# Transformer block with gated mixing, cross-attention to a memory and SiLU feed-forward

A Trainium2 kernel in raw Bass, and a series of changes to it. Each change is traced through the code, then its result is given.

Weights arrive as numbered panels in the two slots of `raw`, loaded by the sync engine once `lo_ready` shows that a slot's previous panel has been consumed. For each panel scalar writes a rounded high part to `wh` and raises `hi_ready`, and vector writes the remainder to `wl` and raises `lo_ready`. Tensor waits for `lo_ready`, accumulates three matmuls per product in eight PSUM banks and raises `panel_done`, which lets scalar reuse the slot. Scalar and vector move finished banks to SBUF, also as high and low parts, while gpsimd computes squares, sums and inverse square roots. Counting semaphores order the engines, and most loops are unrolled, so each wait names an absolute count.

## The inputs

The reference program's inputs, by name, type and shape:

~~~text
x: float32 [1, 512, 1024]
mem: float32 [1, 256, 1024]
g_mix: float32 [1, 1024]
w_in: float32 [1, 1024, 6144]
b_gate: float32 [1, 3, 1024]
a_ln_g: float32 [1, 512]
a_ln_b: float32 [1, 512]
a_ws: float32 [1, 4, 128, 128]
a_bs: float32 [1, 4, 128]
b_conv: float32 [1, 3, 512]
c_wg: float32 [1, 4, 128, 128]
c_scale: float32 [1, 512]
w_branch_a: float32 [1, 512, 1024]
w_branch_b: float32 [1, 512, 1024]
w_branch_c: float32 [1, 512, 1024]
w_o: float32 [1, 1024, 1024]
g_xattn: float32 [1, 1024]
g_mem: float32 [1, 1024]
w_xq: float32 [1, 1024, 1024]
w_xkv: float32 [1, 1024, 2048]
w_xo: float32 [1, 1024, 1024]
g_ffn: float32 [1, 1024]
w_ffn_in: float32 [1, 1024, 5632]
w_ffn_out: float32 [1, 2816, 1024]
g_final: float32 [1024]
~~~

## The kernel

This version passes the check below. Parts that the changes do not touch are left out, as marked.

~~~python
from contextlib import ExitStack
import numpy as np
import concourse.bass as bass
from concourse import mybir
F32 = mybir.dt.float32
F32R = mybir.dt.float32r
ACT = mybir.ActivationFunctionType
ALU = mybir.AluOpType
AX_X = mybir.AxisListType.X
P = 128
D = 1024
S = 512
M = 256
CHUNK = 128
HEADS = 4
HD = D // HEADS
HID = 2816
BW = 512
KT = D // P
TT = S // P
MT = M // P
BT = BW // P
HT = HID // P
EPS = 1e-6
PANEL = 2048
SLOTS = 2
PAD = 16
# ... lines 28 to 41 left out
PANELS = FO0 + HT // 2
C_MEM, C_MIX, C_X, C_FFN = 0, 8, 16, 24
C_BG = 32
C_SC = C_BG + 24
C_CV = C_SC + 4
C_BS = C_CV + 12
C_INV = C_BS + 4
COLS = C_INV + 4 * PAD
def build(nc, weights, x_in, mem_in, cols_in, sgu_in, wg_in, ln_g_in, ln_b_in, gf_in, out):
    base = -(-nc.sbuf_base // 32) * 32
    def at(name, kib, shape, dt=F32):
        return nc.alloc_sbuf_tensor_at(name, [P] + shape, dt, offset=base + int(kib * 1024))
# ... lines 54 to 56 left out
    X = at("X", 48, [KT, S])
# ... lines 58 to 117 left out
    RM = 0
    VM = 4
    SU, SS, MU, VR, RS = 8, 12, 16, 20, 24
    MX, NB, SUM, REC = 28, 32, 36, 40
    FS, FV, FR = 44, 52, 56
    XV, XR, QV, QR, GV, GR = 60, 64, 68, 72, 76, 80
    with ExitStack() as ctx:
        bank = [ctx.enter_context(nc.psum_tensor(f"bank{i}", [P, S], F32)) for i in range(8)]
        def sem(name):
            return ctx.enter_context(nc.semaphore(name))
        landed = [sem(f"landed{i}") for i in range(SLOTS)]
        hi_ready, lo_ready = sem("hi_ready"), sem("lo_ready")
        panel_done = sem("panel_done")
        mem_here, x_here, cols_here = sem("mem_here"), sem("x_here"), sem("cols_here")
        ln_here, ws_here, wg_here, gf_here = sem("ln_here"), sem("ws_here"), sem("wg_here"), sem("gf_here")
        const_ready = sem("const_ready")
        pool_step, dve_step, act_step = sem("pool_step"), sem("dve_step"), sem("act_step")
        memh_ready, meml_ready = sem("memh_ready"), sem("meml_ready")
        acc_m_ready, sums_m, var_m_ready, rstd_m_ready, spread_m, spread_m_read = (
            sem(n) for n in ("acc_m_ready", "sums_m", "var_m_ready", "rstd_m_ready", "spread_m", "spread_m_read"))
        acc_x_ready, sums_x, var_x_ready, rstd_x_ready, spread_x = (
            sem(n) for n in ("acc_x_ready", "sums_x", "var_x_ready", "rstd_x_ready", "spread_x"))
        xs_ready, hh_ready, hl_ready = sem("xs_ready"), sem("hh_ready"), sem("hl_ready")
# ... lines 141 to 164 left out
            sem(n) for n in ("gate_even", "up_even", "g_scaled", "u_scaled", "silu_ready", "u_prod", "hidh_ready", "hidl_ready"))
        fo_tile, f_sq, f_var, f_rstd, f_out, stored = (sem(n) for n in ("fo_tile", "f_sq", "f_var", "f_rstd", "f_out", "stored"))
        block = ctx.enter_context(nc.Block())
        def col(i):
            return cols[:, i:i + 1]
        def small(i, n=1):
            return sm[:, i:i + n]
        @block.sync
        def _(sp):
            sp.dma_start(memr[:], mem_in).then_inc(mem_here, 16)
            for n in range(SLOTS):
                sp.dma_start(raw[:, n, :], weights[n]).then_inc(landed[n], 16)
            sp.dma_start(X[:], x_in).then_inc(x_here, 16)
            with sp.Fori(1, PANELS // 2) as i:
                for s in range(SLOTS):
                    sp.wait_ge(lo_ready, 2 * i + (s - 1))
                    sp.dma_start(raw[:, s, :], weights[2 * i + s]).then_inc(landed[s], 16)
            sp.wait_ge(lo_ready, PANELS - 2)
            sp.dma_start(raw[:, 0, :], weights[PANELS - 1]).then_inc(landed[0], 16)
            for t in range(TT):
                sp.wait_ge(f_out, 2 * t + 2)
                sp.dma_start(out[t * P:(t + 1) * P, :], outb[:, t, :]).then_inc(stored, 16)
            sp.wait_ge(stored, 16 * TT)
        @block.gpsimd
        def _(pool):
            steps = [0]
            def chain(ins):
                steps[0] += 1
                ins.then_inc(pool_step, 1)
                pool.wait_ge(pool_step, steps[0])
            pool.dma_start(cols[:], cols_in).then_inc(cols_here, 16)
            pool.dma_start(ln_g[:], ln_g_in.to_broadcast([P, BW])).then_inc(ln_here, 16)
            pool.dma_start(ln_b[:], ln_b_in.to_broadcast([P, BW])).then_inc(ln_here, 16)
            pool.dma_start(wsr[:], sgu_in).then_inc(ws_here, 16)
            chain(nc.gpsimd.memset(ident[:], 0.0))
            nc.gpsimd.memset(ones[:], 1.0).then_inc(const_ready, 1)
            nc.gpsimd.memset(cst[:], -0.5).then_inc(const_ready, 1)
            nc.gpsimd.affine_select(out=ident[:], in_=ident[:], compare_op=ALU.not_equal, fill=1.0, base=0,
                                    pattern=[[-1, P]], channel_multiplier=1).then_inc(const_ready, 1)
            pool.wait_ge(const_ready, 3)
            def rsqrt(dst, src, n):
                return nc.gpsimd.tensor_tensor(dst, src, cst[:].to_broadcast([P, n]), ALU.pow)
            def fold(buf, n, last):
                while n > last:
                    n //= 2
                    chain(nc.gpsimd.tensor_tensor(buf[:, 0:n], buf[:, 0:n], buf[:, n:2 * n], ALU.add))
            pool.wait_ge(mem_here, 16)
            chain(nc.gpsimd.tensor_tensor(sq[:], memr[:].rearrange("p k m -> p (k m)"),
                                          memr[:].rearrange("p k m -> p (k m)"), ALU.mult))
            fold(sq, PANEL, 2 * M)
            chain(nc.gpsimd.tensor_tensor(acc_m[:], sq[:, 0:M], sq[:, M:2 * M], ALU.add))
            nc.gpsimd.tensor_copy(acc_m[:], acc_m[:]).then_inc(acc_m_ready, 1)
            pool.wait_ge(acc_m_ready, 1)
            pool.wait_ge(var_m_ready, 1)
            rsqrt(small(RM, MT), small(VM, MT), MT).then_inc(rstd_m_ready, 1)
            pool.wait_ge(x_here, 16)
            for half in range(2):
                xv = X[:, 4 * half:4 * half + 4, :].rearrange("p k s -> p (k s)")
# ... lines 223 to 226 left out
                else:
                    chain(nc.gpsimd.tensor_tensor(sq[:, 0:S], sq[:, 0:S], sq[:, S:2 * S], ALU.add))
                    nc.gpsimd.tensor_tensor(acc_x[:], acc_x[:], sq[:, 0:S], ALU.add).then_inc(acc_x_ready, 1)
            pool.wait_ge(var_x_ready, 1)
            rsqrt(small(XR, TT), small(XV, TT), TT).then_inc(rstd_x_ready, 1)
            pool.wait_ge(ws_here, 16)
            for g in range(4):
                nc.gpsimd.affine_select(out=wsr[:, g, :], in_=wsr[:, g, :], compare_op=ALU.is_ge, fill=0.0, base=0,
                                        pattern=[[1, CHUNK]], channel_multiplier=-1).then_inc(ws_masked, 1)
            for t in range(TT):
                pool.wait_ge(sv_var, t + 1)
                rsqrt(small(RS + t), small(VR + t), 1).then_inc(sv_rstd, 1)
            pool.wait_ge(mixed, 4)
            pool.dma_start(wgr[:], wg_in).then_inc(wg_here, 16)
            def sum_squares(ready, done):
                for k in range(KT):
                    pool.wait_ge(ready, k + 1)
                    dst = acc2 if k == 0 else sqt
                    ins = nc.gpsimd.tensor_tensor(dst[:], X[:, k, :], X[:, k, :], ALU.mult)
                    chain(ins)
                    if k:
                        ins = nc.gpsimd.tensor_tensor(acc2[:], acc2[:], sqt[:], ALU.add)
                        if k < KT - 1:
                            chain(ins)
                        else:
                            ins.then_inc(done, 1)
            sum_squares(x2_ready, acc_2)
            pool.wait_ge(var_2, 1)
            rsqrt(small(QR, TT), small(QV, TT), TT).then_inc(rstd_2, 1)
            sum_squares(x3_ready, acc_3)
            pool.wait_ge(acc_3, 1)
            pool.dma_start(gf[:], gf_in.to_broadcast([P, D])).then_inc(gf_here, 16)
            pool.wait_ge(var_3, 1)
            rsqrt(small(GR, TT), small(GV, TT), TT).then_inc(rstd_3, 1)
            for t in range(TT):
                pool.wait_ge(f_var, t + 1)
                rsqrt(small(FR + t), small(FV + t), 1).then_inc(f_rstd, 1)
        @block.scalar
        def _(act):
            copy = lambda o, i, **kw: nc.scalar.activation(o, i, ACT.Copy, **kw)
            def split_hi(n):
                act.wait_ge(landed[n % SLOTS], 16 * (n // SLOTS + 1))
                if n >= SLOTS:
                    act.wait_ge(panel_done, n - SLOTS + 1)
                copy(wh[:, n % SLOTS, :], raw[:, n % SLOTS, :]).then_inc(hi_ready, 1)
            act.wait_ge(mem_here, 16)
            act.wait_ge(cols_here, 16)
            for k in range(KT):
                copy(memh[:, k, :], memr[:, k, :], scale=col(C_MEM + k)).then_inc(memh_ready, 1)
            split_hi(0)
            split_hi(K0 + 1)
            split_hi(K0 + 2)
            for n in range(4):
                if n:
                    split_hi(K0 + n + 2)
                act.wait_ge(k_scaled, n + 1)
                copy(kh[:, 2 * n:2 * n + 2, :], bank[n][:].rearrange("p (t m) -> p t m", t=2)).then_inc(kh_ready, 1)
            act.wait_ge(rstd_m_ready, 1)
            for half in range(2):
                if half == 0:
                    split_hi(V0 + 2)
                else:
                    split_hi(V0 + 4)
                for mt in range(MT):
                    b = (6 if half == 0 else 4) + mt
                    if mt == 0:
                        act.wait_ge(v_even, half + 1)
                    else:
                        act.wait_ge(panel_done, V0 + 2 * half + 2)
                    copy(vh[:, mt, half * S:(half + 1) * S], bank[b][:], scale=small(RM + mt)).then_inc(vh_ready, 1)
                if half == 0:
                    split_hi(V0 + 3)
                    for k in range(KT):
                        act.wait_ge(xs_ready, k + 1)
                        copy(hh[:, k, :], xs[:, k % 4, :], scale=col(C_MIX + k)).then_inc(hh_ready, 1)
            split_hi(SV0 + 1)
            split_hi(SV0 + 2)
            for t in range(TT):
                if t < TT - 1:
                    act.wait_ge(sv_tile, t + 1)
                else:
                    act.wait_ge(panel_done, SV0 + 2)
                nc.scalar.activation(vg[:, t, :], bank[t][:], ACT.Gelu, accum_out=small(SU + t)).then_inc(sv_gelu, 1)
            act.wait_ge(ws_masked, 4)
            copy(wsh[:], wsr[:]).then_inc(wsh_ready, 1)
            split_hi(SU0 + 1)
            for t in range(TT):
                act.wait_ge(sv_centred, t + 1)
                nc.scalar.activation(svh[:, t, :], vg[:, t, :], ACT.Square, accum_out=small(SS + t)).then_inc(sv_squared, 1)
            for t in range(TT):
                act.wait_ge(sv_normed, t + 1)
                copy(svh[:, t, :], vg[:, t, :]).then_inc(svh_ready, 1)
            split_hi(SU0 + 2)
            for t in range(TT):
# ... lines 321 to 326 left out
            for n in range(2):
                split_hi(GC0 + n + 1)
                for t in range(2):
                    act.wait_ge(gc_even if t == 0 else panel_done, n + 1 if t == 0 else GC0 + n + 1)
                    copy(cv[:, 2 * n + t, :], bank[2 * n + t][:]).then_inc(gc_ready, 1)
            split_hi(XI0 + 1)
            split_hi(XI0 + 2)
            for g in range(BT):
                act.wait_ge(a_fm, g + 1)
                copy(acth[:, g, :], bank[4 + g][:]).then_inc(acth_ready, 1)
            for n in range(2):
                split_hi(PC0 + n + 1)
                for t in range(2):
                    act.wait_ge(pc_even if t == 0 else panel_done, n + 1 if t == 0 else PC0 + n + 1)
                    if n == 0 and t == 0:
                        act.wait_ge(pad_ready, 2)
                    copy(zp[:, 2 * n + t, PAD:PAD + S], bank[2 * n + t][:]).then_inc(zp_ready, 1)
            def pool_hi(g):
                act.wait_ge(pooled, g + 1)
                copy(acth[:, 2 * BT + g, :], zp[:, g, PAD:PAD + S]).then_inc(poolh_ready, 1)
            for n in range(2):
                split_hi(GB0 + n + 1)
                if n == 0:
                    act.wait_ge(wg_here, 16)
                    copy(wgh[:], wgr[:]).then_inc(wgh_ready, 1)
                for g in ((0, 1, 2), (3,))[n]:
                    pool_hi(g)
                for t in range(2):
                    i = 2 * n + t
                    act.wait_ge(low_read, i + 1)
                    copy(acth[:, BT + i, :], cv[:, i, :]).then_inc(acth_ready, 1)
            split_hi(GA0 + 1)
            for g in range(4):
# ... lines 360 to 390 left out
            def q_hi(h):
                if h >= 2:
                    act.wait_ge(scores, h - 1)
                for t in range(2):
                    act.wait_ge(q_scaled, 2 * h + t + 1)
                    copy(qh[:, h % 2, t, :], bank[2 * (h % 2) + t][:]).then_inc(qh_ready, 1)
            def exps(h):
                act.wait_ge(max_ready, h + 1)
                if h >= 2:
                    act.wait_ge(probs_t, 2 * (h - 2) + 2)
                for t in range(TT):
                    nc.scalar.activation(pr[:, h % 2, t, :], bank[4 + t // 2][:, (t % 2) * M:(t % 2 + 1) * M], ACT.Exp,
                                         bias=small(NB + t), scale=float(HD) ** -0.5,
                                         accum_out=small(SUM + t)).then_inc(exp_ready, 1)
            def pt_hi(h):
                for mt in range(MT):
                    act.wait_ge(probs_t, 2 * h + mt + 1)
                    if h >= 2:
                        act.wait_ge(heads_out, 2 * (h - 2) + 2)
                    copy(pth[:, h % 2, mt, :], bank[6 + mt][:]).then_inc(pth_ready, 1)
            def o_hi(h):
                for t in range(2):
                    act.wait_ge(heads_out, 2 * h + t + 1)
                    copy(oh[:, 2 * h + t, :], bank[6 + t][:]).then_inc(oh_ready, 1)
            split_hi(Q0 + 1)
            q_hi(0)
# ... lines 417 to 435 left out
            for n in range(4):
                if n:
                    split_hi(XO0 + n + 1)
                for t in range(2):
                    i = 2 * n + t
                    act.wait_ge(x3_ready, i + 1)
                    copy(hh[:, i, :], X[:, i, :], scale=col(C_FFN + i)).then_inc(hh_ready, 1)
            split_hi(FI0 + 1)
            with act.Fori(0, HT // 2) as it:
                for t in range(2):
                    act.wait_ge(g_scaled, it * 2 + (t + 1))
                    nc.scalar.activation(gt[:, t, :], gt[:, t, :], ACT.Silu).then_inc(silu_ready, 1)
                act.wait_ge(landed[0], it * 16 + 16 * ((FI0 + 2) // SLOTS + 1))
                act.wait_ge(panel_done, it * 2 + (FI0 + 1))
                copy(wh[:, 0, :], raw[:, 0, :]).then_inc(hi_ready, 1)
                for t in range(2):
                    act.wait_ge(u_prod, it * 2 + (t + 1))
                    copy(hidh[:, it * 2 + t, :], ut[:, t, :]).then_inc(hidh_ready, 1)
                act.wait_ge(landed[1], it * 16 + 16 * ((FI0 + 3) // SLOTS + 1))
                act.wait_ge(panel_done, it * 2 + (FI0 + 2))
                copy(wh[:, 1, :], raw[:, 1, :]).then_inc(hi_ready, 1)
            for n in range(FO0 + 2, PANELS):
                split_hi(n)
            dump = raw[:].rearrange("p s (q c) -> p (s q) c", c=S)
            for t in range(TT):
# ... lines 461 to 464 left out
                for half in range(2):
                    nc.scalar.activation(dump[:, 2 * t + half, :], bank[(4 + 2 * t + half) % 8][:], ACT.Square,
                                         accum_out=small(FS + 2 * t + half)).then_inc(f_sq, 1)
        @block.vector
        def _(dve):
            V = nc.vector
            steps = [0]
            def chain(ins):
                steps[0] += 1
                ins.then_inc(dve_step, 1)
                dve.wait_ge(dve_step, steps[0])
            def f32(ap):
                return ap.bitcast(F32)
            def lo(dst, v, hi):
                return V.tensor_tensor(dst, v, f32(hi), ALU.subtract)
            def lo_scaled(dst, v, scale, hi):
                return V.scalar_tensor_tensor(out=dst, in0=v, scalar=scale, in1=f32(hi), op0=ALU.mult, op1=ALU.subtract)
            def split_lo(n):
                dve.wait_ge(hi_ready, n + 1)
                lo(wl[:, n % SLOTS, :], raw[:, n % SLOTS, :], wh[:, n % SLOTS, :]).then_inc(lo_ready, 1)
            dve.wait_ge(cols_here, 16)
            for k in range(KT):
                dve.wait_ge(memh_ready, k + 1)
                lo_scaled(meml[:, k, :], memr[:, k, :], col(C_MEM + k), memh[:, k, :]).then_inc(meml_ready, 1)
            split_lo(0)
            split_lo(1)
            dve.wait_ge(sums_m, 1)
            V.tensor_scalar(small(VM, MT), bank[4][:, 0:MT], 1.0 / D, EPS, ALU.mult, ALU.add).then_inc(var_m_ready, 1)
            split_lo(K0 + 2)
            dve.wait_ge(spread_m, 1)
            V.tensor_copy(rstd_m[:], bank[4][:]).then_inc(spread_m_read, 1)
            dve.wait_ge(spread_m_read, 1)
            for n in range(4):
                if n:
                    split_lo(K0 + n + 2)
                dve.wait_ge(panel_done, K0 + n + 1)
                V.tensor_tensor(bank[n][:], bank[n][:], rstd_m[:], ALU.mult).then_inc(k_scaled, 1)
                dve.wait_ge(kh_ready, n + 1)
                lo(kl[:, 2 * n:2 * n + 2, :], bank[n][:].rearrange("p (t m) -> p t m", t=2),
                   kh[:, 2 * n:2 * n + 2, :]).then_inc(kl_ready, 1)
            for half in range(2):
                if half == 0:
                    split_lo(V0 + 2)
                    dve.wait_ge(sums_x, 1)
                    V.tensor_scalar(small(XV, TT), bank[0][:, 0:TT], 1.0 / D, EPS, ALU.mult, ALU.add).then_inc(var_x_ready, 1)
                else:
                    split_lo(V0 + 4)
                for mt in range(MT):
                    b = (6 if half == 0 else 4) + mt
                    dve.wait_ge(vh_ready, 2 * half + mt + 1)
                    cs = slice(half * S, (half + 1) * S)
                    lo_scaled(vl[:, mt, cs], bank[b][:], small(RM + mt), vh[:, mt, cs]).then_inc(vl_ready, 1)
                if half == 0:
                    split_lo(V0 + 3)
                    dve.wait_ge(spread_x, 1)
                    for k in range(KT + 1):
                        if k < KT:
# ... lines 522 to 529 left out
            for t in range(TT):
                dve.wait_ge(sv_gelu, t + 1)
                chain(V.tensor_scalar(small(MU + t), small(SU + t), -1.0 / BW, None, ALU.mult))
                V.tensor_scalar(vg[:, t, :], vg[:, t, :], small(MU + t), None, ALU.add).then_inc(sv_centred, 1)
            dve.wait_ge(wsh_ready, 1)
            lo(wsl[:], wsr[:], wsh[:]).then_inc(wsl_ready, 1)
            split_lo(SU0 + 1)
            dve.wait_ge(ln_here, 32)
            for t in range(TT):
                dve.wait_ge(sv_squared, t + 1)
                V.tensor_scalar(small(VR + t), small(SS + t), 1.0 / BW, EPS, ALU.mult, ALU.add).then_inc(sv_var, 1)
            for t in range(TT):
                dve.wait_ge(sv_rstd, t + 1)
# ... lines 543 to 546 left out
            for t in range(TT):
                dve.wait_ge(svh_ready, t + 1)
                lo(svl[:, t, :], vg[:, t, :], svh[:, t, :]).then_inc(svl_ready, 1)
            split_lo(SU0 + 2)
            split_lo(GC0 + 1)
            split_lo(GC0 + 2)
            for g in range(4):
# ... lines 554 to 556 left out
                V.scalar_tensor_tensor(out=dst, in0=bank[4 + g][:].rearrange("p (c d) -> p c d", c=TT),
                                       scalar=col(C_BS + g), in1=dst, op0=ALU.add, op1=ALU.mult).then_inc(a_tok, 1)
            V.memset(zp[:, :, 0:PAD], 0.0).then_inc(pad_ready, 1)
            for n in range(2):
# ... lines 561 to 573 left out
            for g in range(BT):
                dve.wait_ge(acth_ready, g + 1)
                lo(actl[:, g, :], bank[4 + g][:], acth[:, g, :]).then_inc(actl_ready, 1)
            split_lo(PC0 + 1)
            split_lo(PC0 + 2)
# ... lines 579 to 594 left out
            def pool_lo(g):
                dve.wait_ge(poolh_ready, g + 1)
                lo(actl[:, 2 * BT + g, :], zp[:, g, PAD:PAD + S], acth[:, 2 * BT + g, :]).then_inc(pooll_ready, 1)
# ... lines 598 to 626 left out
            def merged_lo(i):
                dve.wait_ge(mh_ready, i + 1)
                lo(ml[:, i, :], merged[:, i, :], mh[:, i, :]).then_inc(ml_ready, 1)
# ... lines 630 to 652 left out
            def residual_lo(i, gain, first):
                dve.wait_ge(hh_ready, first + i + 1)
                lo_scaled(hl[:, i, :], X[:, i, :], col(gain + i), hh[:, i, :]).then_inc(hl_ready, 1)
# ... lines 656 to 662 left out
            def q_lo(h):
                for t in range(2):
                    b = 2 * (h % 2) + t
                    dve.wait_ge(q_even if t == 0 else panel_done, h + 1 if t == 0 else Q0 + h + 1)
                    V.tensor_tensor(bank[b][:], bank[b][:], rstd_q[:], ALU.mult).then_inc(q_scaled, 1)
                for t in range(2):
                    dve.wait_ge(qh_ready, 2 * h + t + 1)
                    lo(ql[:, h % 2, t, :], bank[2 * (h % 2) + t][:], qh[:, h % 2, t, :]).then_inc(ql_ready, 1)
            def softmax(h):
                dve.wait_ge(scores, h + 1)
                for b in range(2):
                    ins = V.tensor_reduce(small(MX + 2 * b, 2), bank[4 + b][:].rearrange("p (t m) -> p t m", t=2), AX_X, ALU.max)
                    chain(ins)
                V.tensor_scalar(small(NB, TT), small(MX, TT), -float(HD) ** -0.5, None, ALU.mult).then_inc(max_ready, 1)
                dve.wait_ge(exp_ready, TT * (h + 1))
                chain(V.reciprocal(small(REC, TT), small(SUM, TT)))
                for t in range(TT):
                    V.tensor_scalar(pr[:, h % 2, t, :], pr[:, h % 2, t, :], small(REC + t), None, ALU.mult).then_inc(probs, 1)
            def pt_lo(h):
                for mt in range(MT):
                    dve.wait_ge(pth_ready, 2 * h + mt + 1)
                    lo(ptl[:, h % 2, mt, :], bank[6 + mt][:], pth[:, h % 2, mt, :]).then_inc(ptl_ready, 1)
            def o_lo(h):
                for t in range(2):
                    dve.wait_ge(oh_ready, 2 * h + t + 1)
                    lo(ol[:, 2 * h + t, :], bank[6 + t][:], oh[:, 2 * h + t, :]).then_inc(ol_ready, 1)
# ... lines 689 to 722 left out
            dve.wait_ge(sums_3, 1)
            V.tensor_scalar(small(GV, TT), bank[4][:, 0:TT], 1.0 / D, EPS, ALU.mult, ALU.add).then_inc(var_3, 1)
            split_lo(FI0 + 1)
            dve.wait_ge(spread_3, 1)
            V.tensor_copy(rstd_f[:], bank[4][:]).then_inc(spread_3_read, 1)
            dve.wait_ge(spread_3_read, 1)
            with dve.Fori(0, HT // 2) as it:
                for t in range(2):
                    dve.wait_ge(gate_even if t == 0 else panel_done, it * 1 + 1 if t == 0 else it * 2 + (FI0 + 1))
                    V.tensor_tensor(gt[:, t, :], bank[t][:], rstd_f[:], ALU.mult).then_inc(g_scaled, 1)
                dve.wait_ge(hi_ready, it * 2 + (FI0 + 3))
                lo(wl[:, 0, :], raw[:, 0, :], wh[:, 0, :]).then_inc(lo_ready, 1)
                for t in range(2):
                    dve.wait_ge(up_even if t == 0 else panel_done, it * 1 + 1 if t == 0 else it * 2 + (FI0 + 2))
                    V.tensor_tensor(ut[:, t, :], bank[2 + t][:], rstd_f[:], ALU.mult).then_inc(u_scaled, 1)
                    dve.wait_ge(u_scaled, it * 2 + (t + 1))
                    dve.wait_ge(silu_ready, it * 2 + (t + 1))
                    V.tensor_tensor(ut[:, t, :], ut[:, t, :], gt[:, t, :], ALU.mult).then_inc(u_prod, 1)
                    dve.wait_ge(hidh_ready, it * 2 + (t + 1))
                    lo(hidl[:, it * 2 + t, :], ut[:, t, :], hidh[:, it * 2 + t, :]).then_inc(hidl_ready, 1)
                dve.wait_ge(hi_ready, it * 2 + (FI0 + 4))
                lo(wl[:, 1, :], raw[:, 1, :], wh[:, 1, :]).then_inc(lo_ready, 1)
            for n in range(FO0 + 2, PANELS):
                split_lo(n)
            dve.wait_ge(gf_here, 16)
            for t in range(TT):
                dve.wait_ge(f_sq, 2 * t + 2)
                chain(V.tensor_tensor(small(FV + t), small(FS + 2 * t), small(FS + 2 * t + 1), ALU.add))
                V.tensor_scalar(small(FV + t), small(FV + t), 1.0 / D, EPS, ALU.mult, ALU.add).then_inc(f_var, 1)
                dve.wait_ge(f_rstd, t + 1)
                for half in range(2):
                    cs = slice(half * S, (half + 1) * S)
                    V.scalar_tensor_tensor(out=outb[:, t, cs], in0=bank[(4 + 2 * t + half) % 8][:], scalar=small(FR + t),
                                           in1=gf[:, cs], op0=ALU.mult, op1=ALU.mult).then_inc(f_out, 1)
        @block.tensor
        def _(pe):
            def mm3(dst, lh, ll, rh, rl, start, stop):
                nc.tensor.matmul(dst, lh, rh, start=start, stop=False)
                nc.tensor.matmul(dst, lh, rl, start=False, stop=False)
                return nc.tensor.matmul(dst, ll, rh, start=False, stop=stop)
            def fm_tile(dst, slot, t, rh, rl, ks=range(KT), first=0, ready=None, free=None):
                for k in ks:
                    if ready:
                        pe.wait_ge(ready[0], ready[1] + k + 1)
                    c = slice(k * 256 + t * P, k * 256 + (t + 1) * P)
                    ins = mm3(dst, wh[:, slot, c], wl[:, slot, c], rh(k), rl(k), k == 0, k == KT - 1)
                return ins
            def fm_panel(n, rh, rl, even, free, ready=None, width=S):
                pe.wait_ge(lo_ready, n + 1)
                for t in range(2):
                    if free:
                        pe.wait_ge(*free[t])
                    ins = fm_tile(bank[2 * (n % 2) + t][:, 0:width], n % SLOTS, t, rh, rl, ready=ready)
                    ins.then_inc(even if t == 0 else panel_done, 1)
            def tm_pair(n, banks, lhs, even, before=None):
                for half in range(2):
                    pe.wait_ge(lo_ready, n + half + 1)
                    for t, b in enumerate(banks):
                        if half == 0 and before:
                            before(t)
                        for k in range(4):
                            c = slice(k * S, (k + 1) * S)
                            slot = (n + half) % SLOTS
                            ins = mm3(bank[b][:], *lhs(4 * half + k, t), wh[:, slot, c], wl[:, slot, c],
                                      half == 0 and k == 0, half == 1 and k == 3)
                        if t == len(banks) - 1:
                            ins.then_inc(panel_done, 1)
                        elif half == 1:
                            ins.then_inc(even, 1)
            def sum_columns(dst, acc, tiles):
                for t in range(tiles):
                    ins = nc.tensor.matmul(dst[:, t:t + 1], acc[:, t * P:(t + 1) * P], ones[:, 0:1], start=True, stop=True)
                return ins
            def spread(dst, first, tiles):
                for t in range(tiles):
                    ins = nc.tensor.matmul(dst[:, t * P:(t + 1) * P], small(first + t).to_broadcast([P, P]), ident[:],
                                           start=True, stop=True)
                return ins
            h_hi, h_lo = (lambda k: hh[:, k, :]), (lambda k: hl[:, k, :])
            for n in range(4):
                pe.wait_ge(lo_ready, K0 + n + 1)
                for t in range(2):
                    ins = fm_tile(bank[n][:, t * M:(t + 1) * M], (K0 + n) % SLOTS, t, lambda k: memh[:, k, :],
                                  lambda k: meml[:, k, :], ready=(meml_ready, 0))
                ins.then_inc(panel_done, 1)
                if n == 0:
                    pe.wait_ge(acc_m_ready, 1)
                    pe.wait_ge(const_ready, 3)
                    sum_columns(bank[4], acc_m, MT).then_inc(sums_m, 1)
                if n == 1:
                    pe.wait_ge(rstd_m_ready, 1)
                    spread(bank[4][:, 0:M], RM, MT)
                    spread(bank[4][:, M:2 * M], RM, MT).then_inc(spread_m, 1)
            def mem_pair(k, t):
                return memh[:, k, t * P:(t + 1) * P], meml[:, k, t * P:(t + 1) * P]
            tm_pair(V0, (6, 7), mem_pair, v_even)
            pe.wait_ge(acc_x_ready, 1)
            pe.wait_ge(kl_ready, 4)
            sum_columns(bank[0], acc_x, TT).then_inc(sums_x, 1)
            def spread_rstd_x(t):
                if t == 0:
                    pe.wait_ge(spread_m_read, 1)
                if t == 1:
                    pe.wait_ge(rstd_x_ready, 1)
                    spread(bank[0], XR, TT).then_inc(spread_x, 1)
            tm_pair(V0 + 2, (4, 5), mem_pair, v_even, before=spread_rstd_x)
            def h_pair(k, t):
                return hh[:, k, t * P:(t + 1) * P], hl[:, k, t * P:(t + 1) * P]
            pe.wait_ge(hl_ready, KT)
            tm_pair(SV0, (0, 1, 2, 3), h_pair, sv_tile)
            tm_pair(SU0, (4, 5, 6, 7), h_pair, su_tile, before=lambda t: pe.wait_ge(vl_ready, 4))
            for n in range(2):
                fm_panel(GC0 + n, h_hi, h_lo, gc_even, [(sv_gelu, 2 * n + t + 1) for t in range(2)])
            pe.wait_ge(svl_ready, TT)
            pe.wait_ge(wsl_ready, 1)
            for g in range(4):
                pe.wait_ge(su_gelu, g + 1)
                c = slice(g * P, (g + 1) * P)
                mm3(bank[4 + g][:].rearrange("p (c d) -> p c d", c=TT), wsh[:, g, :], wsl[:, g, :],
# ... lines 842 to 859 left out
            def gate_panel(b, half, j):
                slot = (3 * half + j) % 2
                pe.wait_ge(lo_ready, b * 6 + (GA0 + 3 * half + j + 1))
                for t in range(2):
                    pe.wait_ge(low_read, b * 8 + (4 * half + 2 * j + t + 1))
                    ins = fm_tile(bank[2 * j + t][:], slot, t, h_hi, h_lo)
                    ins.then_inc(ga_even if t == 0 else panel_done, 1)
            def branch_panel(b, half):
                slot = (3 * half + 2) % 2
                pe.wait_ge(lo_ready, b * 6 + (GA0 + 3 * half + 3))
                for t in range(4):
                    pe.wait_ge(high_read, b * 8 + (4 * half + t + 1))
# ... lines 872 to 888 left out
            def q_panel(h):
                n = Q0 + h
                pe.wait_ge(lo_ready, n + 1)
                for t in range(2):
                    pe.wait_ge(*((x2_ready, 2 * (h + 2) + t + 1) if h < 2 else (ql_ready, 2 * (h - 2) + t + 1)))
                    ins = fm_tile(bank[2 * (h % 2) + t][:], n % SLOTS, t, h_hi, h_lo, ready=(hl_ready, KT))
                    ins.then_inc(q_even if t == 0 else panel_done, 1)
                    if h == 0 and t == 0:
                        pe.wait_ge(acc_2, 1)
                        pe.wait_ge(high_read, 4 + 20 + 1)
                        sum_columns(bank[4], acc2, TT).then_inc(sums_2, 1)
                    if h == 0 and t == 1:
                        pe.wait_ge(rstd_2, 1)
                        spread(bank[4], QR, TT).then_inc(spread_2, 1)
            def score(h):
                pe.wait_ge(ql_ready, 2 * h + 2)
# ... lines 905 to 916 left out
            def transpose_probs(h):
                pe.wait_ge(probs, TT * (h + 1))
                if h == 0:
                    pe.wait_ge(high_read, 4 + 24)
                else:
                    pe.wait_ge(ol_ready, 2 * h)
                for mt in range(MT):
                    for t in range(TT):
                        ins = nc.tensor.transpose(bank[6 + mt][:, t * P:(t + 1) * P], pr[:, h % 2, t, mt * P:(mt + 1) * P], ident[:])
                    ins.then_inc(probs_t, 1)
            def head_out(h):
                pe.wait_ge(ptl_ready, 2 * h + 2)
                for t in range(2):
                    for mt in range(MT):
                        c = slice(h * HD + t * P, h * HD + (t + 1) * P)
                        ins = mm3(bank[6 + t][:], vh[:, mt, c], vl[:, mt, c], pth[:, h % 2, mt, :], ptl[:, h % 2, mt, :],
                                  mt == 0, mt == MT - 1)
                    ins.then_inc(heads_out, 1)
            def out_part(n, ks, done=False):
                pe.wait_ge(lo_ready, XO0 + n + 1)
                for t in range(2):
                    if ks[0] == 0:
                        pe.wait_ge(*((ql_ready, 2 * (n + 2) + t + 1) if n < 2 else (x3_ready, 2 * (n - 2) + t + 1)))
                    ins = fm_tile(bank[2 * (n % 2) + t][:], (XO0 + n) % SLOTS, t, lambda k: oh[:, k, :],
                                  lambda k: ol[:, k, :], ks=ks, ready=(ol_ready, 0))
                    if done:
                        ins.then_inc(xo_even if t == 0 else panel_done, 1)
# ... lines 944 to 952 left out
            score(2)
            head_out(1)
            out_part(0, range(0, 4))
            transpose_probs(2)
            score(3)
            head_out(2)
            out_part(1, range(0, 4))
            transpose_probs(3)
            out_part(0, range(4, 6))
            out_part(1, range(4, 6))
            head_out(3)
            out_part(0, range(6, 8), True)
            out_part(1, range(6, 8), True)
            out_part(2, range(8), True)
            out_part(3, range(8), True)
            def ffn_in(it, first):
                for j in range(2):
                    n = FI0 + j
                    pe.wait_ge(lo_ready, it * 2 + (n + 1))
                    for t in range(2):
                        if first:
# ... lines 974 to 978 left out
                        if first and j == 0 and t == 0:
                            pe.wait_ge(acc_3, 1)
                            pe.wait_ge(exp_ready, TT * HEADS)
                            sum_columns(bank[4], acc2, TT).then_inc(sums_3, 1)
                        if first and j == 0 and t == 1:
                            pe.wait_ge(rstd_3, 1)
                            spread(bank[4], GR, TT).then_inc(spread_3, 1)
            ffn_in(0, True)
            with pe.Fori(1, HT // 2) as it:
                ffn_in(it, False)
            for n in range(HT // 2):
                pe.wait_ge(lo_ready, FO0 + n + 1)
                pe.wait_ge(hidl_ready, 2 * n + 2)
                slot = (FO0 + n) % SLOTS
# ... lines 993 to 1016 left out
def fm(w):
    n = w.shape[1] // 256
    return w.reshape(KT, P, n, 256).transpose(2, 1, 0, 3).reshape(n, P, PANEL)
def tm(w, width):
    k = PANEL // width
    nk, nc_ = w.shape[0] // (k * P), w.shape[1] // width
    return w.reshape(nk, k, P, nc_, width).transpose(3, 0, 2, 1, 4).reshape(nk * nc_, P, PANEL)
def columns(v):
    return v.reshape(-1, P).T
def kernel(**inputs):
# ... lines 1027 to 1058 left out
    aps = [nc.dram_tensor(k, v.shape, mybir.dt.from_np(v.dtype), kind="ExternalInput").ap() for k, v in arrays.items()]
    out = nc.dram_tensor("out", (S, D), F32, kind="ExternalOutput").ap()
# ... lines 1061 to 1064 left out
~~~

## The check

Each version is built for the chip and then run in the instruction-level simulator with its race detector on. The run must end, and the outputs must be finite and agree with the reference within bounds. A version can fail by a data race (a PSUM bank conflict among them), a semaphore race, a deadlock, NaN or inf, wrong values, a read of memory that it has not written, or a refusal by the build. The simulator fills memory that was never written with NaN and refuses most reads of bytes that still belong to an earlier tile.

## Change 1, to the kernel above

~~~diff
--- before.py
+++ after.py
@@ -128,7 +128,9 @@
         landed = [sem(f"landed{i}") for i in range(SLOTS)]
         hi_ready, lo_ready = sem("hi_ready"), sem("lo_ready")
         panel_done = sem("panel_done")
-        mem_here, x_here, cols_here = sem("mem_here"), sem("x_here"), sem("cols_here")
+        mem_here = [sem(f"mem_here{i}") for i in range(2)]
+        x_here, cols_here = sem("x_here"), sem("cols_here")
+        first_landed, first_hi, first_lo = sem("first_landed"), sem("first_hi"), sem("first_lo")
         ln_here, ws_here, wg_here, gf_here = sem("ln_here"), sem("ws_here"), sem("wg_here"), sem("gf_here")
         const_ready = sem("const_ready")
         pool_step, dve_step, act_step = sem("pool_step"), sem("dve_step"), sem("act_step")
@@ -171,9 +173,12 @@
             return sm[:, i:i + n]
         @block.sync
         def _(sp):
-            sp.dma_start(memr[:], mem_in).then_inc(mem_here, 16)
-            for n in range(SLOTS):
-                sp.dma_start(raw[:, n, :], weights[n]).then_inc(landed[n], 16)
+            half = PANEL // 2
+            sp.dma_start(memr[:, 0:4, :], mem_in[:, 0:4, :]).then_inc(mem_here[0], 16)
+            sp.dma_start(raw[:, 0, 0:half], weights[0, :, 0:half]).then_inc(first_landed, 16)
+            sp.dma_start(memr[:, 4:8, :], mem_in[:, 4:8, :]).then_inc(mem_here[1], 16)
+            sp.dma_start(raw[:, 0, half:PANEL], weights[0, :, half:PANEL]).then_inc(landed[0], 16)
+            sp.dma_start(raw[:, 1, :], weights[1]).then_inc(landed[1], 16)
             sp.dma_start(X[:], x_in).then_inc(x_here, 16)
             with sp.Fori(1, PANELS // 2) as i:
                 for s in range(SLOTS):
@@ -192,7 +197,6 @@
                 steps[0] += 1
                 ins.then_inc(pool_step, 1)
                 pool.wait_ge(pool_step, steps[0])
-            pool.dma_start(cols[:], cols_in).then_inc(cols_here, 16)
             pool.dma_start(ln_g[:], ln_g_in.to_broadcast([P, BW])).then_inc(ln_here, 16)
             pool.dma_start(ln_b[:], ln_b_in.to_broadcast([P, BW])).then_inc(ln_here, 16)
             pool.dma_start(wsr[:], sgu_in).then_inc(ws_here, 16)
@@ -208,7 +212,8 @@
                 while n > last:
                     n //= 2
                     chain(nc.gpsimd.tensor_tensor(buf[:, 0:n], buf[:, 0:n], buf[:, n:2 * n], ALU.add))
-            pool.wait_ge(mem_here, 16)
+            for i in range(2):
+                pool.wait_ge(mem_here[i], 16)
             chain(nc.gpsimd.tensor_tensor(sq[:], memr[:].rearrange("p k m -> p (k m)"),
                                           memr[:].rearrange("p k m -> p (k m)"), ALU.mult))
             fold(sq, PANEL, 2 * M)
@@ -269,11 +274,15 @@
                 if n >= SLOTS:
                     act.wait_ge(panel_done, n - SLOTS + 1)
                 copy(wh[:, n % SLOTS, :], raw[:, n % SLOTS, :]).then_inc(hi_ready, 1)
-            act.wait_ge(mem_here, 16)
+            act.dma_start(cols[:], cols_in).then_inc(cols_here, 16)
             act.wait_ge(cols_here, 16)
-            for k in range(KT):
-                copy(memh[:, k, :], memr[:, k, :], scale=col(C_MEM + k)).then_inc(memh_ready, 1)
-            split_hi(0)
+            for half in range(2):
+                act.wait_ge(mem_here[half], 16)
+                for k in range(4 * half, 4 * half + 4):
+                    copy(memh[:, k, :], memr[:, k, :], scale=col(C_MEM + k)).then_inc(memh_ready, 1)
+                act.wait_ge(first_landed if half == 0 else landed[0], 16)
+                cs = slice(half * PANEL // 2, (half + 1) * PANEL // 2)
+                copy(wh[:, 0, cs], raw[:, 0, cs]).then_inc(first_hi if half == 0 else hi_ready, 1)
             split_hi(K0 + 1)
             split_hi(K0 + 2)
             for n in range(4):
@@ -483,10 +492,14 @@
                 dve.wait_ge(hi_ready, n + 1)
                 lo(wl[:, n % SLOTS, :], raw[:, n % SLOTS, :], wh[:, n % SLOTS, :]).then_inc(lo_ready, 1)
             dve.wait_ge(cols_here, 16)
-            for k in range(KT):
-                dve.wait_ge(memh_ready, k + 1)
-                lo_scaled(meml[:, k, :], memr[:, k, :], col(C_MEM + k), memh[:, k, :]).then_inc(meml_ready, 1)
-            split_lo(0)
+            for half in range(2):
+                dve.wait_ge(mem_here[half], 16)
+                for k in range(4 * half, 4 * half + 4):
+                    dve.wait_ge(memh_ready, k + 1)
+                    lo_scaled(meml[:, k, :], memr[:, k, :], col(C_MEM + k), memh[:, k, :]).then_inc(meml_ready, 1)
+                dve.wait_ge(first_hi if half == 0 else hi_ready, 1)
+                cs = slice(half * PANEL // 2, (half + 1) * PANEL // 2)
+                lo(wl[:, 0, cs], raw[:, 0, cs], wh[:, 0, cs]).then_inc(first_lo if half == 0 else lo_ready, 1)
             split_lo(1)
             dve.wait_ge(sums_m, 1)
             V.tensor_scalar(small(VM, MT), bank[4][:, 0:MT], 1.0 / D, EPS, ALU.mult, ALU.add).then_inc(var_m_ready, 1)
@@ -504,9 +517,9 @@
                    kh[:, 2 * n:2 * n + 2, :]).then_inc(kl_ready, 1)
             for half in range(2):
                 if half == 0:
-                    split_lo(V0 + 2)
                     dve.wait_ge(sums_x, 1)
                     V.tensor_scalar(small(XV, TT), bank[0][:, 0:TT], 1.0 / D, EPS, ALU.mult, ALU.add).then_inc(var_x_ready, 1)
+                    split_lo(V0 + 2)
                 else:
                     split_lo(V0 + 4)
                 for mt in range(MT):
@@ -774,8 +787,10 @@
                         pe.wait_ge(*free[t])
                     ins = fm_tile(bank[2 * (n % 2) + t][:, 0:width], n % SLOTS, t, rh, rl, ready=ready)
                     ins.then_inc(even if t == 0 else panel_done, 1)
-            def tm_pair(n, banks, lhs, even, before=None):
+            def tm_pair(n, banks, lhs, even, before=None, between=None):
                 for half in range(2):
+                    if half and between:
+                        between()
                     pe.wait_ge(lo_ready, n + half + 1)
                     for t, b in enumerate(banks):
                         if half == 0 and before:
@@ -829,6 +844,7 @@
             def h_pair(k, t):
                 return hh[:, k, t * P:(t + 1) * P], hl[:, k, t * P:(t + 1) * P]
             pe.wait_ge(hl_ready, KT)
+            pe.wait_ge(kl_ready, 4)
             tm_pair(SV0, (0, 1, 2, 3), h_pair, sv_tile)
             tm_pair(SU0, (4, 5, 6, 7), h_pair, su_tile, before=lambda t: pe.wait_ge(vl_ready, 4))
             for n in range(2):
@@ -959,8 +975,8 @@
             out_part(1, range(0, 4))
             transpose_probs(3)
             out_part(0, range(4, 6))
+            head_out(3)
             out_part(1, range(4, 6))
-            head_out(3)
             out_part(0, range(6, 8), True)
             out_part(1, range(6, 8), True)
             out_part(2, range(8), True)
~~~

The change splits the `memr` load and the first panel into halves with their own semaphores, moves the `cols` load to the scalar queue, and reorders `split_lo(V0 + 2)` and `head_out(3)`. Two things are to be checked: whether `lo_ready` at 1 covers both halves of `wl[:, 0, :]`, and whether `head_out(3)` finds banks 6 and 7 already read and its `ptl_ready` wait reachable in its earlier place.

Vector makes two `lo` calls on panel 0. The first awaits `first_hi`, writes columns 0 to 1023 of `wl[:, 0, :]` and raises `first_lo`; the second awaits `hi_ready` at 1, writes columns 1024 to 2047 and raises `lo_ready`. Four `lo_scaled` calls stand between them, and the Trainium skill's page "PSUM — Partial Sum Buffer" states that the VectorE queue is strict FIFO. So `lo_ready` at 1 follows both halves. Of the two halves only the second raises `landed[0]`, `hi_ready` and `lo_ready`, so the counts of later panels are unchanged. Vector's wait for `sums_x` now precedes `split_lo(V0 + 2)`, but what tensor awaits before raising `sums_x`, namely `lo_ready` through V0 + 2, `kl_ready` at 4 and gpsimd's `acc_x_ready`, does not depend on that call: vector's K loop supplies the first two.

`transpose_probs(3)` fills banks 6 and 7. `pt_hi(3)` copies them, and `pt_lo(3)` reads each after its `pth_ready`, which brings `ptl_ready` to 8, the count that `head_out(3)` awaits. Both banks are read by then. `pt_hi(3)` needs `probs_t` from `transpose_probs(3)` and `heads_out` at 4 from `head_out(1)`, both still ahead of `head_out(3)`. The overtaken `out_part(1, range(4, 6))` has `done=False`: it raises no semaphore, so nothing can be waiting for it, and it accumulates in banks 2 and 3.

Verdict: it passes the check.

Result: the version passed the check.

## Change 2, to the kernel above

~~~diff
--- before.py
+++ after.py
@@ -495,8 +495,8 @@
             V.tensor_copy(rstd_m[:], bank[4][:]).then_inc(spread_m_read, 1)
             dve.wait_ge(spread_m_read, 1)
             for n in range(4):
-                if n:
-                    split_lo(K0 + n + 2)
+                if n > 1:
+                    split_lo(K0 + n + 1)
                 dve.wait_ge(panel_done, K0 + n + 1)
                 V.tensor_tensor(bank[n][:], bank[n][:], rstd_m[:], ALU.mult).then_inc(k_scaled, 1)
                 dve.wait_ge(kh_ready, n + 1)
~~~

The change makes the vector engine's K loop call `split_lo(K0 + n + 1)` from `n` equal to 2 instead of `split_lo(K0 + n + 2)` from `n` equal to 1. Two things are to be checked: whether the `hi_ready`, `panel_done` and `lo_ready` waits among the engines can all be met in the new order, and whether the `split_lo` calls still cover every panel once, in order, through `V0 + 2`.

Vector calls `split_lo(K0 + 3)` at `n` equal to 2; scalar supplies that `hi_ready` count at its own `n` equal to 1, before it awaits `k_scaled` at 2. `split_lo(K0 + 4)` is preceded by scalar's call in the same way. Inside the K loop every wait is met.

Vector's calls now run 0, 1, K0 + 2, K0 + 3, K0 + 4 and then `split_lo(V0 + 2)`. V0 is K0 + 4, so panel V0 + 1 gets none, and from there `split_lo(n)` leaves `lo_ready` at n instead of n + 1.

`out_part(1, range(0, 4))` awaits XO0 + 2, so it needs `split_lo(XO0 + 2)` and hence `split_hi(XO0 + 2)`. Scalar makes that call after awaiting `x3_ready` at 1, the count that frees `bank[0]` of its finished sum. That sum ends in `out_part(0, range(6, 8), True)`, behind tensor's blocked call. The circle is closed, and `transpose_probs(3)`, which `pt_lo(3)` needs, is behind it too.

The second half of `tm_pair(V0, ...)` also reads stale `wl` of panel K0 + 3, but only finished outputs would show that.

Verdict: it deadlocks.

Result: the version deadlocked.

~~~text
DeadlockException: Deadlock detected!
simulate(): machine quiescent with 18 timeline(s) still parked — deadlock:
  core 0 I-1511: parked on SemWait { wait: SyncWait { sync_type: semaphore, id: 196, ant_name: Some("pth_ready"), wait_mode: sem_ge_imm, wait_value: Some(7), wait_reg: None }, receive_overhead_ns: 7 }
  core 0 I-1513: parked on DeviceAcquire { device: Engine { engine: DVE, component: WAIT_STAGE }, role: OTHER, parts: DeviceParts { mask: 65535, mode: 0 } }
  core 0 I-1515: parked on DeviceAcquire { device: Engine { engine: DVE, component: WAIT_STAGE }, role: OTHER, parts: DeviceParts { mask: 65535, mode: 0 } }
  core 0 I-1517: parked on DeviceAcquire { device: Engine { engine: DVE, component: WAIT_STAGE }, role: OTHER, parts: DeviceParts { mask: 65535, mode: 0 } }
[cut]
~~~

## Change 3, on top of change 1

~~~diff
--- before.py
+++ after.py
@@ -815,10 +815,14 @@
                 return ins
             h_hi, h_lo = (lambda k: hh[:, k, :]), (lambda k: hl[:, k, :])
             for n in range(4):
-                pe.wait_ge(lo_ready, K0 + n + 1)
-                for t in range(2):
-                    ins = fm_tile(bank[n][:, t * M:(t + 1) * M], (K0 + n) % SLOTS, t, lambda k: memh[:, k, :],
-                                  lambda k: meml[:, k, :], ready=(meml_ready, 0))
+                for t in range(2):
+                    for ks in (range(4), range(4, 8)):
+                        if n == 0 and ks[0] == 0:
+                            pe.wait_ge(first_lo, 1)
+                        else:
+                            pe.wait_ge(lo_ready, K0 + n + 1)
+                        ins = fm_tile(bank[n][:, t * M:(t + 1) * M], (K0 + n) % SLOTS, t, lambda k: memh[:, k, :],
+                                      lambda k: meml[:, k, :], ks=ks, ready=(meml_ready, 0))
                 ins.then_inc(panel_done, 1)
                 if n == 0:
                     pe.wait_ge(acc_m_ready, 1)
~~~

The change issues each K tile's matmuls in two groups of four `k`, and lets the first group of panel 0 wait on `first_lo` instead of `lo_ready`. Two things are to be checked: whether `first_lo` covers every column of `wh` and `wl` that `k` 0 to 3 read for both `t`, and whether each accumulation in `bank[n]` still starts once and stops once across the two `fm_tile` calls.

`first_lo` is raised by vector's `lo` into columns 0 to 1023 of `wl[:, 0, :]`, after `first_hi`, which scalar raises with its copy into the same columns of `wh`. `fm_tile` reads from `k * 256 + t * P` to `k * 256 + (t + 1) * P`. For `k` 3 and `t` 1 that is 896 to 1024, so `k` 0 to 3 stay in the first half for both `t`. The second group awaits `lo_ready` at 1, each `k` still awaits `meml_ready` at `k + 1`, and neither scalar nor vector needs tensor before `first_lo`.

`mm3` takes its start from `k == 0` and its stop from `k == KT - 1`. The first call therefore supplies the only start and the second the only stop, with nothing but waits between. The Trainium skill's page "PSUM — Partial Sum Buffer" says a starting matmul clears the written-bits of its whole bank, not the data. Both tiles share `bank[n]`, but `t` is the outer loop, so all eight `k` of tile 0 precede the start of tile 1. `ins` is tile 1's last matmul, and `panel_done` rises once per `n`.

Verdict: it passes the check.

Result: the version passed the check.

## Change 4, to the kernel above

~~~diff
--- before.py
+++ after.py
@@ -274,16 +274,14 @@
             for k in range(KT):
                 copy(memh[:, k, :], memr[:, k, :], scale=col(C_MEM + k)).then_inc(memh_ready, 1)
             split_hi(0)
-            split_hi(K0 + 1)
-            split_hi(K0 + 2)
             for n in range(4):
-                if n:
-                    split_hi(K0 + n + 2)
+                split_hi(K0 + n + 1)
                 act.wait_ge(k_scaled, n + 1)
                 copy(kh[:, 2 * n:2 * n + 2, :], bank[n][:].rearrange("p (t m) -> p t m", t=2)).then_inc(kh_ready, 1)
             act.wait_ge(rstd_m_ready, 1)
             for half in range(2):
                 if half == 0:
+                    split_hi(V0 + 1)
                     split_hi(V0 + 2)
                 else:
                     split_hi(V0 + 4)
@@ -495,8 +493,8 @@
             V.tensor_copy(rstd_m[:], bank[4][:]).then_inc(spread_m_read, 1)
             dve.wait_ge(spread_m_read, 1)
             for n in range(4):
-                if n:
-                    split_lo(K0 + n + 2)
+                if n > 1:
+                    split_lo(K0 + n + 1)
                 dve.wait_ge(panel_done, K0 + n + 1)
                 V.tensor_tensor(bank[n][:], bank[n][:], rstd_m[:], ALU.mult).then_inc(k_scaled, 1)
                 dve.wait_ge(kh_ready, n + 1)
@@ -504,6 +502,7 @@
                    kh[:, 2 * n:2 * n + 2, :]).then_inc(kl_ready, 1)
             for half in range(2):
                 if half == 0:
+                    split_lo(V0 + 1)
                     split_lo(V0 + 2)
                     dve.wait_ge(sums_x, 1)
                     V.tensor_scalar(small(XV, TT), bank[0][:, 0:TT], 1.0 / D, EPS, ALU.mult, ALU.add).then_inc(var_x_ready, 1)
~~~

The change moves the `split_hi` calls around the K loop one panel later on the scalar engine, and shifts the vector engine's `split_lo` calls in and after that loop. Two things are to be checked: whether each panel through `V0 + 2` gets one `split_hi` and one `split_lo` in order, and whether the `hi_ready` count awaited by `split_lo(K0 + 2)` can be reached before scalar's first `k_scaled` wait.

Scalar's calls now run `split_hi(0)`, then K0 + 1 to K0 + 4 inside the loop, then V0 + 1 and V0 + 2. Vector's run 0, 1, K0 + 2 before the loop, K0 + 3 and K0 + 4 at `n` equal to 2 and 3, then V0 + 1 and V0 + 2. With V0 equal to K0 + 4, each panel gets one call of each kind, in order.

Scalar reaches `act.wait_ge(k_scaled, n + 1)` at `n` equal to 0 having made only `split_hi(0)` and `split_hi(K0 + 1)`, so `hi_ready` stands at 2. Vector's `split_lo(K0 + 2)` awaits 3. The third increment is `split_hi(K0 + 2)`, which scalar makes at `n` equal to 1, behind its wait for `k_scaled` at 1. That increment is vector's first `V.tensor_tensor(bank[n][:], bank[n][:], rstd_m[:], ALU.mult)`, which stands after `split_lo(K0 + 2)` on vector.

Scalar waits for vector and vector for scalar. `lo_ready` stays at 2, so tensor stops before panel K0 + 2 and sync stops before loading panel 4.

Verdict: it deadlocks.

Result: the version deadlocked.

~~~text
DeadlockException: Deadlock detected!
simulate(): machine quiescent with 17 timeline(s) still parked — deadlock:
  core 0 I-1815: parked on SemWait { wait: SyncWait { sync_type: semaphore, id: 103, ant_name: Some("lo_ready"), wait_mode: sem_ge_imm, wait_value: Some(3), wait_reg: None }, receive_overhead_ns: 12 }
  core 0 I-198: parked on SemWait { wait: SyncWait { sync_type: semaphore, id: 126, ant_name: Some("var_x_ready"), wait_mode: sem_ge_imm, wait_value: Some(1), wait_reg: None }, receive_overhead_ns: 35 }
  core 0 I-200: parked on DeviceAcquire { device: Engine { engine: Pool, component: WAIT_STAGE }, role: OTHER, parts: DeviceParts { mask: 65535, mode: 0 } }
  core 0 I-201: parked on DeviceAcquire { device: Engine { engine: Pool, component: WAIT_STAGE }, role: OTHER, parts: DeviceParts { mask: 65535, mode: 0 } }
[cut]
~~~

## Change 5, on top of change 3

~~~diff
--- before.py
+++ after.py
@@ -834,21 +834,17 @@
                     spread(bank[4][:, M:2 * M], RM, MT).then_inc(spread_m, 1)
             def mem_pair(k, t):
                 return memh[:, k, t * P:(t + 1) * P], meml[:, k, t * P:(t + 1) * P]
-            tm_pair(V0, (6, 7), mem_pair, v_even)
-            pe.wait_ge(acc_x_ready, 1)
-            pe.wait_ge(kl_ready, 4)
-            sum_columns(bank[0], acc_x, TT).then_inc(sums_x, 1)
-            def spread_rstd_x(t):
-                if t == 0:
-                    pe.wait_ge(spread_m_read, 1)
-                if t == 1:
-                    pe.wait_ge(rstd_x_ready, 1)
-                    spread(bank[0], XR, TT).then_inc(spread_x, 1)
-            tm_pair(V0 + 2, (4, 5), mem_pair, v_even, before=spread_rstd_x)
+            def sums_of_x():
+                pe.wait_ge(acc_x_ready, 1)
+                pe.wait_ge(kl_ready, 1)
+                sum_columns(bank[0], acc_x, TT).then_inc(sums_x, 1)
+            tm_pair(V0, (6, 7), mem_pair, v_even, between=sums_of_x)
+            pe.wait_ge(rstd_x_ready, 1)
+            spread(bank[0], XR, TT).then_inc(spread_x, 1)
+            tm_pair(V0 + 2, (4, 5), mem_pair, v_even, before=lambda t: pe.wait_ge(spread_m_read, 1))
             def h_pair(k, t):
                 return hh[:, k, t * P:(t + 1) * P], hl[:, k, t * P:(t + 1) * P]
             pe.wait_ge(hl_ready, KT)
-            pe.wait_ge(kl_ready, 4)
             tm_pair(SV0, (0, 1, 2, 3), h_pair, sv_tile)
             tm_pair(SU0, (4, 5, 6, 7), h_pair, su_tile, before=lambda t: pe.wait_ge(vl_ready, 4))
             for n in range(2):
@@ -979,8 +975,8 @@
             out_part(1, range(0, 4))
             transpose_probs(3)
             out_part(0, range(4, 6))
+            out_part(1, range(4, 6))
             head_out(3)
-            out_part(1, range(4, 6))
             out_part(0, range(6, 8), True)
             out_part(1, range(6, 8), True)
             out_part(2, range(8), True)
~~~

The change runs the `acc_x` column sums between the halves of `tm_pair(V0, ...)`, issues the `spread_x` matmuls before the next pair, relaxes the `kl_ready` waits, and swaps `head_out(3)` with `out_part(1, range(4, 6))`. Two things are to be checked: whether `hl_ready` at `KT` implies that the `kl` reads of banks 1 to 3 are finished, and whether `sums_x` and `rstd_x_ready` can be reached where tensor now needs them.

Vector's K loop issues the four `lo(kl...)` reads of banks 0 to 3, each after its `kh_ready`. Behind that loop come `var_x_ready`, `split_lo(V0 + 2)` and `dve.wait_ge(spread_x, 1)`. Tensor reaches `pe.wait_ge(hl_ready, KT)` only after `tm_pair(V0 + 2, ...)` has awaited `lo_ready` at V0 + 3, the increment of `split_lo(V0 + 2)`. The VectorE queue is strict FIFO, as the Trainium skill's page "PSUM — Partial Sum Buffer" states, so the `kl` reads of banks 1 to 3 are over before `tm_pair(SV0, ...)`. Of these four banks only bank 0 is reused sooner, and `kl_ready` at 1 covers it.

The halves of `tm_pair(V0, ...)` await `lo_ready` at V0 + 1 and V0 + 2, which vector supplies in its K loop at `n` equal to 2 and 3. Between them `acc_x_ready` comes from gpsimd, which needs `x_here` and the earlier `var_m_ready`. Vector awaits `sums_x` before `split_lo(V0 + 2)` and raises `var_x_ready`; gpsimd then raises `rstd_x_ready`. Nothing in that chain needs later tensor work, and it proves that bank 0's sums were read before `spread` overwrites them. The swap restores the first kernel's order: `out_part(1, range(4, 6))` awaits the same `ol_ready` counts as `out_part(0, range(4, 6))` just ahead of it, and its `lo_ready` count was awaited by `out_part(1, range(0, 4))`, so it cannot hold up `head_out(3)`.

Verdict: it passes the check.

Result: the version passed the check.
